# Starting the first two pick groups inside the query-projection loop: new ring-slot order, earlier top-k, and deferred modulation columns

A Trainium2 kernel in raw Bass, reviewed for correctness before it was run.

## The reference

~~~python
import jax, jax.numpy as jnp
from jax import lax
import numpy as np
D_MODEL = 1024
BATCH = 1
SEQ = 256
DEPTH = 2
HEAD_DIM = 64
BLOCK = 128
SWA_Q_HEADS = 8
SWA_KV_HEADS = 2
SWA_GROUP = SWA_Q_HEADS // SWA_KV_HEADS
SWA_WINDOW = 128
SB_HEADS = 8
ROPE_THETA = 10000.0
SWA_WIDTH = SWA_Q_HEADS * HEAD_DIM
SWA_KV_WIDTH = SWA_KV_HEADS * HEAD_DIM
SB_WIDTH = SB_HEADS * HEAD_DIM
N_BRANCHES = 2
OFF_K_SWA = SWA_WIDTH
OFF_V_SWA = OFF_K_SWA + SWA_KV_WIDTH
OFF_Q_SB = OFF_V_SWA + SWA_KV_WIDTH
OFF_K_SB = OFF_Q_SB + SB_WIDTH
OFF_V_SB = OFF_K_SB + SB_WIDTH
OFF_GATE_SWA = OFF_V_SB + SB_WIDTH
OFF_GATE_SB = OFF_GATE_SWA + D_MODEL
IN_COLS = OFF_GATE_SB + D_MODEL
IN_SPLITS = (OFF_K_SWA, OFF_V_SWA, OFF_Q_SB, OFF_K_SB, OFF_V_SB, OFF_GATE_SWA, OFF_GATE_SB)
PEER_HEADS = 8
PEER_NKEYS = 128
PEER_EXPERTS = PEER_NKEYS * PEER_NKEYS
PEER_TOPK = 16
PEER_QDIM = 256
PEER_HALF = PEER_QDIM // 2
PEER_CHUNK = 128
N_MOD = 6
NORM_EPS = 1e-6
NEG_INF = -1e30
kernel_name = "hybrid_swa_stickbreak_peer_adaln"
def rms_norm(x, g):
    x32 = x.astype(jnp.float32)
    y = x32 * lax.rsqrt(jnp.mean(x32 * x32, axis=-1, keepdims=True) + NORM_EPS)
    return (y * g.astype(jnp.float32)).astype(x.dtype)
def apply_rope(x, positions):
    dh = x.shape[-1]
    half = dh // 2
    inv_freq = jnp.power(ROPE_THETA, -jnp.arange(half, dtype=jnp.float32) * (2.0 / dh))
    ang = positions.astype(jnp.float32)[..., None] * inv_freq
    cos = jnp.cos(ang)[:, :, None, :]
    sin = jnp.sin(ang)[:, :, None, :]
    x32 = x.astype(jnp.float32)
    x1, x2 = x32[..., :half], x32[..., half:]
    return jnp.concatenate([x1 * cos - x2 * sin, x2 * cos + x1 * sin], axis=-1).astype(x.dtype)
def sliding_window_attention(q, k, v, sinks):
    B, S = q.shape[0], q.shape[1]
    nb = S // BLOCK
    qb = q.reshape(B, nb, BLOCK, SWA_KV_HEADS, SWA_GROUP, HEAD_DIM)
    def banded(t):
        tb = t.reshape(B, nb, BLOCK, SWA_KV_HEADS, HEAD_DIM)
        prev = jnp.pad(tb, ((0, 0), (1, 0), (0, 0), (0, 0), (0, 0)))[:, :-1]
        return jnp.concatenate([prev, tb], axis=2)
    kw, vw = banded(k), banded(v)
    scores = jnp.einsum('bnqhgd,bnkhd->bnhgqk', qb, kw).astype(jnp.float32) * (HEAD_DIM ** -0.5)
    qi = jnp.arange(BLOCK)[:, None] + BLOCK
    kj = jnp.arange(2 * BLOCK)[None, :]
    diff = qi - kj
    in_window = (diff >= 0) & (diff < SWA_WINDOW)
    key_abs = jnp.arange(nb)[:, None] * BLOCK - BLOCK + kj
    valid = in_window[None] & (key_abs >= 0)[:, None, :]
    scores = jnp.where(valid[None, :, None, None], scores, NEG_INF)
    sink = jnp.broadcast_to(
        sinks.astype(jnp.float32).reshape(1, 1, SWA_KV_HEADS, SWA_GROUP, 1, 1),
        scores.shape[:-1] + (1,))
    probs = jax.nn.softmax(jnp.concatenate([scores, sink], axis=-1), axis=-1)[..., :-1]
    out = jnp.einsum('bnhgqk,bnkhd->bnqhgd', probs.astype(v.dtype), vw)
    return out.reshape(B, S, SWA_WIDTH)
def stick_breaking_attention(q, k, v):
    B, S = q.shape[0], q.shape[1]
    nb = S // BLOCK
    qb = q.reshape(B, nb, BLOCK, SB_HEADS, HEAD_DIM).transpose(1, 0, 3, 2, 4)
    kt = k.transpose(0, 2, 1, 3)
    vt = v.transpose(0, 2, 1, 3)
    kpos = jnp.arange(S)
    def one_block(args):
        q_blk, blk = args
        z = jnp.einsum('bhqd,bhkd->bhqk', q_blk, kt).astype(jnp.float32) * (HEAD_DIM ** -0.5)
        qpos = blk * BLOCK + jnp.arange(BLOCK)
        strict = kpos[None, :] < qpos[:, None]
        log_1m = jnp.where(strict, jax.nn.log_sigmoid(-z), 0.0)
        between = lax.cumsum(log_1m, axis=3, reverse=True) - log_1m
        attn = jnp.where(strict, jnp.exp(jax.nn.log_sigmoid(z) + between), 0.0)
        return jnp.einsum('bhqk,bhkd->bhqd', attn.astype(vt.dtype), vt)
    out = lax.map(one_block, (qb, jnp.arange(nb)))
    return out.transpose(1, 0, 3, 2, 4).reshape(B, S, SB_WIDTH)
def peer_ffn(h, w_q, sub_keys, u, v):
    B, S, D = h.shape
    q = (h @ w_q).reshape(B, S, PEER_HEADS, 2, PEER_HALF)
    sk = jnp.einsum('bshpd,hpnd->bshpn', q, sub_keys).astype(jnp.float32)
    top_s, top_i = lax.top_k(sk, PEER_TOPK)
    n_cand = PEER_TOPK * PEER_TOPK
    cand_s = (top_s[..., 0, :, None] + top_s[..., 1, None, :]).reshape(B, S, PEER_HEADS, n_cand)
    cand_i = (top_i[..., 0, :, None] * PEER_NKEYS + top_i[..., 1, None, :]).reshape(B, S, PEER_HEADS, n_cand)
    best_s, best_pos = lax.top_k(cand_s, PEER_TOPK)
    expert_idx = jnp.take_along_axis(cand_i, best_pos, axis=-1)
    gates = jax.nn.softmax(best_s, axis=-1)
    n_sel = PEER_HEADS * PEER_TOPK
    nc = (B * S) // PEER_CHUNK
    h_c = h.reshape(nc, PEER_CHUNK, D)
    idx_c = expert_idx.reshape(nc, PEER_CHUNK, n_sel)
    g_c = gates.astype(h.dtype).reshape(nc, PEER_CHUNK, n_sel)
    def chunk(args):
        hc, ic, gc = args
        act = jax.nn.gelu(jnp.einsum('tkd,td->tk', jnp.take(u, ic, axis=0), hc), approximate=False)
        return jnp.einsum('tk,tkd->td', gc * act, jnp.take(v, ic, axis=0))
    return lax.map(chunk, (h_c, idx_c, g_c)).reshape(B, S, D)
def setup_inputs(seed: int = 0) -> dict:
    key = jax.random.key(seed)
    ks = jax.random.split(key, 20)
    f32 = jnp.float32
    d = D_MODEL
    x = jax.random.normal(ks[0], (BATCH, SEQ, d), f32)
    c = jax.random.normal(ks[1], (BATCH, d), f32)
    offsets = jax.random.randint(ks[2], (BATCH, 1), 0, 512, dtype=jnp.int32)
    positions = (offsets + jnp.arange(SEQ, dtype=jnp.int32)[None, :]).astype(jnp.int32)
    ada_w = jax.random.normal(ks[3], (DEPTH, d, N_MOD * d), f32) * d ** -0.5
    ada_b = jax.random.normal(ks[4], (DEPTH, N_MOD * d), f32) * 0.02
    norm1_g = 1.0 + 0.02 * jax.random.normal(ks[5], (DEPTH, d), f32)
    w_in = jax.random.normal(ks[6], (DEPTH, d, IN_COLS), f32) * d ** -0.5
    swa_sinks = jax.random.normal(ks[7], (DEPTH, SWA_Q_HEADS), f32) * 0.5
    w_branch_swa = jax.random.normal(ks[8], (DEPTH, SWA_WIDTH, d), f32) * SWA_WIDTH ** -0.5
    w_branch_sb = jax.random.normal(ks[9], (DEPTH, SB_WIDTH, d), f32) * SB_WIDTH ** -0.5
    w_out = jax.random.normal(ks[10], (DEPTH, d, d), f32) * d ** -0.5
    norm2_g = 1.0 + 0.02 * jax.random.normal(ks[11], (DEPTH, d), f32)
    peer_wq = jax.random.normal(ks[12], (DEPTH, d, PEER_HEADS * PEER_QDIM), f32) * d ** -0.5
    peer_subkeys = jax.random.normal(ks[13], (DEPTH, PEER_HEADS, 2, PEER_NKEYS, PEER_HALF), f32) * PEER_HALF ** -0.5
    peer_u = jax.random.normal(ks[14], (DEPTH, PEER_EXPERTS, d), f32) * d ** -0.5
    peer_v = jax.random.normal(ks[15], (DEPTH, PEER_EXPERTS, d), f32) * PEER_HEADS ** -0.5
    final_g = 1.0 + 0.02 * jax.random.normal(ks[16], (d,), f32)
    return {"x": x, "c": c, "positions": positions, "ada_w": ada_w, "ada_b": ada_b,
            "norm1_g": norm1_g, "w_in": w_in, "swa_sinks": swa_sinks,
            "w_branch_swa": w_branch_swa, "w_branch_sb": w_branch_sb, "w_out": w_out,
            "norm2_g": norm2_g, "peer_wq": peer_wq, "peer_subkeys": peer_subkeys,
            "peer_u": peer_u, "peer_v": peer_v, "final_g": final_g}
def reference(x, c, positions, ada_w, ada_b, norm1_g, w_in, swa_sinks, w_branch_swa, w_branch_sb,
              w_out, norm2_g, peer_wq, peer_subkeys, peer_u, peer_v, final_g):
    B, S = x.shape[0], x.shape[1]
    c_act = jax.nn.silu(c)
    for l in range(DEPTH):
        mod = c_act @ ada_w[l] + ada_b[l]
        shift1, scale1, gate1, shift2, scale2, gate2 = [m[:, None, :] for m in jnp.split(mod, N_MOD, axis=-1)]
        h = rms_norm(x, norm1_g[l]) * (1.0 + scale1) + shift1
        proj = h @ w_in[l]
        q_a, k_a, v_a, q_b, k_b, v_b, g_a, g_b = jnp.split(proj, IN_SPLITS, axis=-1)
        q_a = apply_rope(q_a.reshape(B, S, SWA_Q_HEADS, HEAD_DIM), positions)
        k_a = apply_rope(k_a.reshape(B, S, SWA_KV_HEADS, HEAD_DIM), positions)
        y_a = sliding_window_attention(q_a, k_a, v_a.reshape(B, S, SWA_KV_HEADS, HEAD_DIM), swa_sinks[l])
        y_b = stick_breaking_attention(q_b.reshape(B, S, SB_HEADS, HEAD_DIM),
                                       k_b.reshape(B, S, SB_HEADS, HEAD_DIM),
                                       v_b.reshape(B, S, SB_HEADS, HEAD_DIM))
        merged = (jax.nn.sigmoid(g_a) * (y_a @ w_branch_swa[l])
                  + jax.nn.sigmoid(g_b) * (y_b @ w_branch_sb[l]))
        x = x + gate1 * (merged @ w_out[l])
        h2 = rms_norm(x, norm2_g[l]) * (1.0 + scale2) + shift2
        x = x + gate2 * peer_ffn(h2, peer_wq[l], peer_subkeys[l], peer_u[l], peer_v[l])
    return rms_norm(x, final_g)
_drawn_inputs = setup_inputs
def setup_inputs(seed=0):
    import zlib
    import numpy as np
    out = dict(_drawn_inputs(seed))
    spreads = {}
    factors = {'swa_sinks': 5.8, 'final_g': 2.815}
    for name, (base, spread) in spreads.items():
        noise = np.random.default_rng([zlib.crc32(name.encode()), seed]).standard_normal(out[name].shape)
        drawn = base * np.exp(spread * noise) if base else spread * noise
        out[name] = __import__('jax').numpy.asarray(drawn.astype(out[name].dtype))
    for name, factor in factors.items():
        out[name] = (out[name] * factor).astype(out[name].dtype)
    return out
~~~

## The kernel before

This version passed the check below.

Parts that the change does not touch are left out, as marked.

~~~python
from contextlib import ExitStack
import numpy as np
import concourse.bass as bass
from concourse import mybir
F32 = mybir.dt.float32
F32R = mybir.dt.float32r
BF16 = mybir.dt.bfloat16
I32 = mybir.dt.int32
U32 = mybir.dt.uint32
ACT = mybir.ActivationFunctionType
ALU = mybir.AluOpType
AX = mybir.AxisListType
P = 128
D = 1024
KD = D // P
T = 256
TT = T // P
HD = 64
CH = KD * P
RAW = 4
W = 4
AHEAD = 3
POOL_LOW = 2
N_QA, N_V, N_QB, N_G, N_BR, N_OUT, N_WQ = 5, 5, 8, 16, 8, 8, 16
SPLITS = N_QA + N_V + N_QB + N_G + N_BR + N_OUT + N_WQ
N_ADA, N_ADA1 = 48, 16
N_ADA2 = N_ADA - N_ADA1
ADA_FIRST = (0, 1, 2, 3, 4, 7, 9)
ADA_HEADS = len(ADA_FIRST)
ADA_STEPS = tuple(range(24))
ADA_BR = (1, 3, 5)
ADA_OUT = ADA_HEADS + len(ADA_STEPS) + len(ADA_BR)
ADA_WQ = (0, 0, 4, 5, 10, 11)
TOPK_WQ = ((1, 0, 0), (2, 0, 1), (3, 0, 2), (3, 0, 3), (6, 1, 0), (7, 1, 1), (8, 1, 2), (9, 1, 3),
           (12, 2, 0), (12, 2, 1), (13, 2, 2), (13, 2, 3))
LOOK = 3
EXP_WQ = 6
SA = 4
AP = 2
AB = SA // AP
M_QA = 0
M_V = M_QA + N_QA
M_QB = M_V + N_V
M_G = M_QB + N_QB
M_BR = M_G + N_G
M_OUT = M_BR + N_BR
M_WQ = M_OUT + N_OUT
assert ADA_OUT + N_OUT + len(ADA_WQ) == N_ADA
assert N_QA == N_V and RAW == W and SPLITS % 2 == 0 and M_V % 2 == 1
E_QA = 0
E_V = E_QA + N_QA
E_QB = E_V + N_V
E_WQ = E_QB + N_QB + N_G
E_SK = E_WQ + N_WQ
EVACS = E_SK
assert EVACS % 2 == 0
HALF = 64
PAIRS = 8
SWA = 4
BLOCKS = ((0, P), (P, 384))
UNITS = 16
PICKS = 16
SLOTS = UNITS * PICKS
RING = 14
LATE = 6
RING_BIG = RING - LATE
DIAGS = 8
GROUP = 4
ROW = 2 * D
EXPERTS = 128 * 128
SHORT = [(n, n + 2) for n in range(SLOTS - PICKS, SLOTS - 2, 2)] + [(SLOTS - 2, SLOTS - 1), (SLOTS - 1, SLOTS)]
GROUP_OF = [(n, n + GROUP) for n in range(0, SLOTS - PICKS, GROUP)] + SHORT
GROUPS = len(GROUP_OF)
EARLY = SLOTS // TT + 16
C_ID, C_TRI, C_ROT = 0, 128, 256
C_SWB = 384
C_SBB = C_SWB + 384
C_ONE = C_SBB + 384
C_IOTA = C_ONE + P
C_MISC = C_IOTA + 128
NCONST = C_MISC + 4
B_QK = 0
B_VT = B_QK + 13 * T
B_GT = B_VT + TT * 640
B_Y = B_GT + 16 * T
B_MG = B_Y + KD * T
B_AT = B_MG + KD * T
RU = 8
B_SQ = B_GT
B_ADA0 = B_SQ + 8 * T
B_H = B_Y
HB = HALF * T
B_QP = RING_BIG * ROW
QP = 4
B_SKV = B_QP + QP * T
B_Q = B_SKV + 16 * 256
B_SUB = 2 * HB - 16 * P
B_RMS = B_SUB - T
B_ADA = B_RMS - SA * CH
K_CUT, K_VAL, K_CAND, K_CCUT, K_REC, K_BEST8, K_POS = 0, 128, 160, 416, 672, 736, 752
K_BEST = 768
K_RECS = K_BEST + 256
K_PRES = K_RECS + 64
K_EXP = K_PRES + 32
K_SUM = K_EXP + 256
Q_DIAG = B_Q
Q_IDX = Q_DIAG + DIAGS * P
Q_DOT = Q_IDX + SLOTS
Q_ACT = Q_DOT + SLOTS
Q_NEG = Q_ACT + SLOTS
B_TK = Q_NEG + UNITS
B_CACT = max(B_AT + RU * 4 * 384, B_TK + K_SUM + 32)
B_SMALL = B_CACT + D
assert B_SMALL + 184 <= B_ADA
assert B_MG + 14 * CH <= B_CACT and B_ADA0 + 2 * CH <= B_Y and B_CACT + D <= B_ADA and 2 * CH == ROW
B_YT0 = B_QP
B_YT1 = B_SKV
B_OUT0 = B_SKV + D
B_SQT = B_QP
NEG = -1e30
LOWEST = -3.0e38
# ... lines 122 to 124 left out
PI_DOWN = 3.1415925
ROUND = 12582912.0
def constants():
# ... lines 128 to 137 left out
    c[:, C_SWB + P:C_SWB + P + T] = np.where((diff >= 0) & (diff < 128), 0.0, NEG)
    before = np.where(a[:, None] < a[None, :], 0.0, NEG)
    c[:, C_SBB:C_SBB + P] = before
    c[:, C_SBB + T:C_SBB + 384] = before
    c[:, C_ONE:C_ONE + P] = 1.0
    c[:, C_IOTA:C_IOTA + P] = a[None, :]
# ... lines 144 to 149 left out
def build(nc, depth, consts, stream, ada, ada_pairs, subkeys, params, xT, cB, pos, final_g, pairs, outT):
    with ExitStack() as ctx:
        def sb(name, shape, dt=F32):
            return ctx.enter_context(nc.sbuf_tensor(name, shape, dt))
        def sem(name):
            return ctx.enter_context(nc.semaphore(name))
        big = sb("big", [P, 2 * HB])
        raw = sb("raw", [P, RAW, CH])
        with nc.sbuf_tensor("wsp", [P, W, 2, CH], F32R) as wsp, nc.sbuf_tensor("hs", [P, 2, KD * T], F32R) as hs:
# ... lines 159 to 166 left out
        acc = ctx.enter_context(nc.psum_tensor("acc", [P, 2, 512], F32))
        pg = ctx.enter_context(nc.psum_tensor("pg", [P, 2, 512], F32))
        yac = ctx.enter_context(nc.psum_tensor("yac", [P, 4, 512], F32))
# ... lines 170 to 180 left out
        vtok_ready = sem("vtok_ready")
        ada_free = sem("ada_free")
        hi_done = sem("hi_done")
        split_done = sem("split_done")
        chunk_done = sem("chunk_done")
        acc_free = sem("acc_free")
        pg_free = sem("pg_free")
# ... lines 188 to 216 left out
        index_done = sem("index_done")
        row_in = [sem(f"row_in{r}") for r in range(RING)]
        h2tok_done = sem("h2tok_done")
        dot_done = sem("dot_done")
        gelu_done = sem("gelu_done")
        weight_done = sem("weight_done")
        diag_done = sem("diag_done")
        slot_done = sem("slot_done")
        gexp_done = sem("gexp_done")
        y0tok_taken = sem("y0tok_taken")
# ... lines 227 to 254 left out
        sinks = par[:, 64:72]
        def adab(g, n=CH):
            return col(B_ADA + g * CH, n)
        def ada_first(a):
            return col(B_MG + a * CH if a < 14 else B_ADA0 + (a - 14) * CH, CH)
        def qk(c):
            return col(B_QK + c * T, T)
        def vtok(t):
            return col(B_VT + t * 640, 640)
        def att(u, b):
            return col(B_AT + (u * 4 + b) * 384, 384)
        def pair(p, b):
            return col(B_AT + ((p % (RU // 2)) * 4 + b) * 768, 768).rearrange("p (a c) -> p a c", a=2)
        def both(constant):
            return constant.unsqueeze(1).to_broadcast([P, 2, 384])
        def top(base, n):
            return col(B_TK + base, n)
        def row(L, n):
            r = n % RING
            if r < RING_BIG:
                return col(r * ROW, ROW)
            r -= RING_BIG
            return late[:, nth(L, SPLITS, SPLITS + r) % W if r < W else r, :]
        def diag(n):
            return col(Q_DIAG + n % DIAGS * P, P)
        class Steps:
            def __init__(self, eng, s):
                self.eng, self.s, self.n = eng, s, 0
            def mark(self, ins):
                self.n += 1
                ins.then_inc(self.s, 1)
            def join(self):
                self.eng.wait_ge(self.s, self.n)
            def link(self, ins):
                self.mark(ins)
                self.join()
            def clear(self):
                if self.n:
                    self.join()
                    self.eng.sem_clear(self.s)
                    self.n = 0
        def nth(L, per_layer, k, i=0, per=0):
            return L * per_layer + i * per + k
        def ada_columns(L):
            return N_ADA if L + 1 < depth else N_ADA2
        def split(L, m, part, lo, hi):
            return wsp[:, nth(L, SPLITS, m) % W, part, lo:hi]
        def rows_landed(eng, L, n):
            per_layer = len(range(n % RING, SLOTS, RING))
            eng.wait_ge(row_in[n % RING], nth(L, per_layer * 16, (n // RING + 1) * 16))
        def token_half(tensor, t, k0=0, k1=KD):
            return tensor.rearrange("p (k t) -> p k t", t=T)[:, k0:k1, t * P:(t + 1) * P]
        def raw_landed(eng, L, n, i=0):
            n = nth(L, SPLITS, n, i, 4)
            eng.wait_ge(landed[n % RAW], (n // RAW + 1) * 16)
        def act_high(act, L, m, i=0):
            raw_landed(act, L, m, i)
            act.wait_ge(chunk_done, nth(L, SPLITS, m + 1, i, 4))
            nc.scalar.activation(split(L, m, 0, 0, CH), raw[:, nth(L, SPLITS, m) % RAW, :],
                                 ACT.Copy).then_inc(hi_done, 1)
        def dve_low(dve, L, m, i=0):
            dve.wait_ge(hi_done, nth(L, SPLITS, m + 1, i, 4))
            nc.vector.tensor_tensor(split(L, m, 1, 0, CH), raw[:, nth(L, SPLITS, m) % RAW, :],
                                    split(L, m, 0, 0, CH).bitcast(F32),
                                    ALU.subtract).then_inc(split_done, 1)
        def chunk_split(pe, L, m, i=0):
            pe.wait_ge(split_done, nth(L, SPLITS, m + 1, i, 4))
        def chunk_used(eng, L, m, i=0):
            eng.wait_ge(chunk_done, nth(L, SPLITS, W + m + 1, i, 4))
        TERMS = ((0, 1), (1, 0), (0, 0))
        def product(pe, out, m, k0=0, k1=KD, L=None, source=None):
            mm = None
            for k in range(k0, k1):
                if source is not None:
                    pe.wait_ge(src_done, nth(L, 4 * KD, source * KD + k + 1))
                for n, (a, b) in enumerate(TERMS):
                    mm = pe.matmul(out, split(L, m, a, k * P, (k + 1) * P), hs[:, b, k * T:(k + 1) * T],
                                   start=(k == k0 and n == 0), stop=(k == k1 - 1 and n == 2))
# ... lines 333 to 335 left out
        def _(sp):
# ... lines 337 to 339 left out
            def load(n, L, i, per):
                n = nth(L, SPLITS, n, i, per)
                sp.dma_start(raw[:, n % RAW, :], stream[n, :, :]).then_inc(landed[n % RAW], 16)
            def load_next(L, n, i=0, per=4):
                sp.wait_ge(split_done, nth(L, SPLITS, n - RAW + 1, i, per))
                load(n, L, i, per)
            def load_first(k):
# ... lines 347 to 364 left out
            for L in range(depth):
                for n in range(RAW, SPLITS):
                    load_next(L, n)
                    if L and n == M_QB:
                        sp.dma_start(col(B_SUB, 2 * CH), subkeys[L, :, :]).then_inc(subkeys_in, 16)
                if L + 1 < depth:
                    load_next(L, SPLITS)
                    load_next(L, SPLITS + 1)
                    sp.wait_ge(topk_done, (L + 1) * UNITS)
                    sp.dma_start(par[:, :], params[L + 1, :, :]).then_inc(params_in, 16)
                    rows_landed(sp, L, SLOTS - 1)
                    load_next(L, SPLITS + 2)
                    load_next(L, SPLITS + 3)
            sp.wait_ge(out0_done, 1)
            sp.dma_start(outT[0, :, :], col(B_OUT0, KD * P)).then_inc(out_stored, 16)
# ... lines 380 to 385 left out
        def _(pe):
            pe.sem_inc(chunk_done, W)
            def ssq(norm):
                for k in range(KD):
# ... lines 390 to 393 left out
            def ssq_half(L, t):
                for k in range(KD):
                    if t == 0 and k == 0:
                        pe.wait_ge(sq0_done, L + 1)
                    elif t == 1 and k % 4 == 0:
                        pe.wait_ge(sq1_done, 2 * L + k // 4 + 1)
                    mm = pe.matmul(yac[:, 1, t * P:(t + 1) * P], ones, col(B_SQT + k * P, P),
                                   start=(k == 0), stop=(k == KD - 1))
                mm.then_inc(ssq_done if t == 1 else ssq0_done, 1)
            def turn(L, t, source):
                for k in range(KD):
                    if t == 0 and k == 0:
                        pe.wait_ge(y0tok_taken, L + 1)
                    elif t == 1 and k % 4 == 0:
                        pe.wait_ge(ytok_taken[k // 4], L + 1)
                    mm = pe.transpose(pg[:, k // 4, k % 4 * P:(k % 4 + 1) * P], col(source + k * P, P), ident)
# ... lines 410 to 413 left out
            def by_features(L, m, e, i=0, source=None):
                pe.wait_ge(acc_free, nth(L, EVACS, e + 1, i, 4))
                chunk_split(pe, L, m, i)
                product(pe, acc[:, e % 2, 0:T], m, L=L, source=source).then_inc(chunk_done, 1)
            def first_two(L, m, e, source):
                outs = [acc[:, (e + c) % 2, 0:T] for c in range(2)]
# ... lines 420 to 428 left out
                for c in range(2):
                    for k in range(KD):
                        if c == 0:
                            pe.wait_ge(src_done, nth(L, 4 * KD, source * KD + k + 1))
                        mm = pe.matmul(outs[c], split(L, m + c, 0, k * P, (k + 1) * P), hs[:, 1, k * T:(k + 1) * T],
                                       start=False, stop=(k == KD - 1))
                    mm.then_inc(chunk_done, 1)
            def rotate(L, n):
                c = n if n < 4 else 12
# ... lines 438 to 441 left out
            def v_by_tokens(L, j):
# ... lines 443 to 445 left out
                for t in range(TT):
# ... lines 447 to 454 left out
                    else:
                        mm.then_inc(chunk_done, 2)
            def v_transposed(L):
                pe.wait_ge(acc_free, nth(L, EVACS, E_V + 3))
# ... lines 459 to 479 left out
            def pair_middle(L, p):
                pe.wait_ge(d2_done, nth(L, PAIRS, p + 1))
                if p == 0:
                    pe.wait_ge(vtok_ready, nth(L, 1, 1))
                elif p <= SWA:
                    pe.wait_ge(a2_done, nth(L, PAIRS, p))
                else:
# ... lines 487 to 521 left out
            def head_subkeys(L, h):
# ... lines 523 to 533 left out
                mm.then_inc(sk_done, 1)
            def add_pick(L, n):
                t = n // (SLOTS // TT)
                pe.wait_ge(diag_done, nth(L, SLOTS, n + 1))
                for w in range(2):
                    mm = pe.matmul(yac[:, 2 * t + w, :], diag(n), row(L, n)[:, D + w * 512:D + (w + 1) * 512],
                                   start=(n % (SLOTS // TT) == 0), stop=(n % (SLOTS // TT) == SLOTS // TT - 1))
                    if n == SLOTS - 1 and w == 0:
                        mm.then_inc(half_done, 1)
                mm.then_inc(slot_done, 1)
            pe.wait_ge(con_in, 32)
            for L in range(depth):
# ... lines 546 to 567 left out
                for i in range(N_BR // 4):
                    for c in range(4):
                        chunk_split(pe, L, M_BR + c, i)
                        pe.wait_ge(pg_free, nth(L, N_BR + N_OUT, c + 1, i, 4))
                        first = None if c else 1
                        product(pe, pg[:, c % 2, 0:T], M_BR + c, 0, 4, L, first)
                        product(pe, pg[:, c % 2, T:2 * T], M_BR + c, 4, 8, L, first).then_inc(chunk_done, 1)
                for i in range(N_OUT // 4):
                    for c in range(4):
                        chunk_split(pe, L, M_OUT + c, i)
                        pe.wait_ge(pg_free, nth(L, N_BR + N_OUT, N_BR + c + 1, i, 4))
                        product(pe, pg[:, c % 2, 0:T], M_OUT + c, L=L,
                                source=None if c else 2).then_inc(chunk_done, 1)
                ssq(nth(L, 2, 2))
                first_two(L, M_WQ, E_WQ, 3)
                head_subkeys(L, 0)
                for c in range(2, N_WQ):
                    by_features(L, M_WQ + c, E_WQ + c)
                    if c >= 4 and c % 2 == 0:
                        head_subkeys(L, c // 2 - 1)
                    if c == 7:
                        h2_by_tokens(0)
                head_subkeys(L, 7)
                pe.wait_ge(acc_free, nth(L, EVACS, EVACS + 2))
                h2_by_tokens(1)
                for n in range(SLOTS):
                    add_pick(L, n)
                    if n == EARLY:
                        turn(L, 0, B_YT0)
                    if n == EARLY + 24:
                        ssq_half(L, 0)
                turn(L, 1, B_YT1)
                ssq_half(L, 1)
        @block.scalar
        def _(act):
            a = Steps(act, act_step)
            act.sem_inc(acc_free, 2)
            nc_act = nc.scalar
            def squares(k0, k1):
                for k in range(k0, k1):
                    nc_act.activation(col(B_SQ + k * T, T), x[:, k * T:(k + 1) * T], ACT.Square).then_inc(sq_done, 1)
            def root(norm):
                if norm % 2 == 0 or norm == 1:
                    act.preload_act_table(ACT.Sqrt)
# ... lines 612 to 620 left out
            def out_square(L, c):
                act.wait_ge(pg_free, nth(L, N_BR + N_OUT, 2 + N_BR + c + 1))
                squares(c, c + 1)
            def store(L, m, e, dst, i=0):
# ... lines 625 to 633 left out
            def pair_a1(L, p):
                act.wait_ge(d1_done, nth(L, PAIRS, p + 1))
                s = st[:, p % 4, :]
                if p < SWA:
                    for b, (lo, hi) in enumerate(BLOCKS):
                        for w in range(2):
                            n = 2 * b + w
# ... lines 641 to 662 left out
            def pick_exp(L, u):
# ... lines 664 to 666 left out
                act.preload_act_table(ACT.Gelu)
            def pick_gelu(L, g):
                act.wait_ge(dot_done, nth(L, GROUPS, g + 1))
                n, end = GROUP_OF[g]
                nc_act.activation(col(Q_ACT + n, end - n), col(Q_DOT + n, end - n),
                                  ACT.Gelu).then_inc(gelu_done, 1)
            def pick_diag(L, g):
                act.wait_ge(weight_done, nth(L, GROUPS, g + 1))
                for n in range(*GROUP_OF[g]):
                    if n >= DIAGS:
                        act.wait_ge(slot_done, nth(L, SLOTS, n - DIAGS + 1))
                    nc_act.activation(diag(n), ident, ACT.Copy, scale=col(Q_ACT + n)).then_inc(diag_done, 1)
            act.wait_ge(c_in, 16)
# ... lines 680 to 683 left out
            for L in range(depth):
# ... lines 685 to 736 left out
                for k in range(KD):
                    act.wait_ge(pg_free, nth(L, N_BR + N_OUT, 2 + k + 1))
                    nc_act.activation(hs[:, 0, k * T:(k + 1) * T], col(B_MG + k * T, T),
                                      ACT.Copy).then_inc(src_hi, 1)
                for c in range(N_OUT):
                    act_high(act, L, M_OUT + c + AHEAD)
                    if c:
                        out_square(L, c - 1)
                out_square(L, N_OUT - 1)
                root(nth(L, 2, 2))
                modulated(L, 1)
                a.clear()
                for c in range(N_WQ):
                    if M_WQ + c + AHEAD < SPLITS:
                        act_high(act, L, M_WQ + c + AHEAD)
                    store(L, M_WQ + c, E_WQ + c, col(B_QP + c % QP * T, T))
                    if c == 1:
                        store_subkeys(L, 0)
                    if c >= 4 and c % 2 == 0:
                        store_subkeys(L, c // 2 - 1)
                    if c == EXP_WQ:
                        pick_exp(L, 0)
                store_subkeys(L, 7)
                for g in range(GROUPS):
                    pick_gelu(L, g)
                    pick_diag(L, g)
                    if g == EARLY // GROUP - 2:
                        act.wait_ge(slot_done, nth(L, SLOTS, SLOTS // TT))
                        nc_act.activation(col(B_YT0, D), yac[:, 0:2, :], ACT.Copy).then_inc(y0tok_taken, 1)
                    if g == EARLY // GROUP + 4:
                        act.wait_ge(x0_taken, L + 1)
                        nc_act.activation(col(B_SQT, KD * P).rearrange("p (k t) -> p k t", t=P),
                                          token_half(x[:, :], 0), ACT.Square).then_inc(sq0_done, 1)
                    if L + 1 < depth and GROUP_OF[g][1] == SLOTS - 6:
                        act.wait_ge(slot_done, nth(L, SLOTS, SLOTS - 8))
                        act_high(act, L + 1, 0)
                        act_high(act, L + 1, 1)
                    if g == EARLY // GROUP + 8:
                        act.preload_act_table(ACT.Sqrt)
                        act.wait_ge(ssq0_done, L + 1)
                        nc_act.activation(rms[:, 0:P], yac[:, 1, 0:P], ACT.Sqrt, bias=eps,
                                          scale=1.0 / D).then_inc(rms0_done, 1)
                    if g % 4 == 0 and g // 4 + 1 < UNITS:
                        pick_exp(L, g // 4 + 1)
                act.preload_act_table(ACT.Sqrt)
                act.wait_ge(half_done, L + 1)
                nc_act.activation(col(B_YT1, D // 2), yac[:, 2, :], ACT.Copy).then_inc(ytok_taken[0], 1)
                for w in range(2):
                    act.wait_ge(x1_taken, 2 * L + w + 1)
                    nc_act.activation(col(B_SQT + w * 4 * P, 4 * P).rearrange("p (k t) -> p k t", t=P),
                                      token_half(x[:, :], 1, 4 * w, 4 * w + 4), ACT.Square).then_inc(sq1_done, 1)
                a.clear()
            root(2 * depth + 1)
        @block.vector
        def _(dve):
# ... lines 792 to 829 left out
            def ada_column(w, out):
                return v.tensor_tensor_reduce(w, w, cact, 1.0, 0.0, ALU.mult, ALU.add, out)
            def ada_next(L, a):
                if a >= ada_columns(L):
                    return
                dve.wait_ge(ada_in[a // AP % AB], nth(L, N_ADA // SA * 16, (a // SA + 1) * 16))
                out = mod[:, N_ADA1 + a:N_ADA1 + a + 1] if a < N_ADA2 else modn[:, a - N_ADA2:a - N_ADA2 + 1]
                ada_column(adab(a % SA), out).then_inc(ada_free, 1)
            def rope(L, n):
                c = n if n < 4 else 12
# ... lines 840 to 844 left out
            def pair_d1(L, p):
                dve.wait_ge(sc_done, nth(L, PAIRS, p + 1))
                z, s = pg[:, :, 0:384], st[:, p % 4, :]
                if p < SWA:
                    d.link(v.scalar_tensor_tensor(pair(p, 0), z, HD ** -0.5, both(con[:, C_SWB:C_SWB + 384]),
                                                  ALU.mult, ALU.add))
                    for b, (lo, hi) in enumerate(BLOCKS):
                        d.mark(v.tensor_reduce(s[:, 2 * b:2 * b + 2], pair(p, 0)[:, :, lo:hi], AX.X, ALU.max))
                    d.join()
                    v.scalar_tensor_tensor(s[:, 4:8].rearrange("p (b a) -> p b a", a=2),
# ... lines 855 to 860 left out
            def pair_d2(L, p):
                dve.wait_ge(a1_done, nth(L, PAIRS, p + 1))
                s = st[:, p % 4, :]
                if p < SWA:
                    d.link(v.tensor_tensor(s[:, 16:20], s[:, 8:12], s[:, 12:16], ALU.add))
                    d.link(v.reciprocal(s[:, 20:24], s[:, 16:20]))
                    for b, (lo, hi) in enumerate(BLOCKS):
                        w = pair(p, 1)[:, :, lo:hi]
                        ins = v.tensor_tensor(w, w, s[:, 20 + 2 * b:22 + 2 * b].unsqueeze(2).to_broadcast(
                            [P, 2, hi - lo]), ALU.mult)
                    ins.then_inc(d2_done, 1)
                else:
                    v.scalar_tensor_tensor(pair(p, 3), pair(p, 0), 0.0, pair(p, 1), ALU.max,
                                           ALU.add).then_inc(d2_done, 1)
            def pair_d3(L, p):
                dve.wait_ge(b_done, nth(L, PAIRS, p + 1))
                v.tensor_tensor(pair(p, 3), pair(p, 0), yac[:, 0:2, 0:384], ALU.subtract).then_inc(d3_done, 1)
            def pair_out(L, p):
                dve.wait_ge(av_done, nth(L, PAIRS, p + 1))
                v.tensor_copy(col(B_Y + p * T, T), yac[:, 2 + p % 2, 0:T]).then_inc(y_taken, 1)
            def top16(values, cut, best, index):
                d.link(v.max(best[:, 0:8], values))
                d.mark(v.max_index(index[:, 0:8], best[:, 0:8], values))
                d.link(v.match_replace(cut, best[:, 0:8], values, LOWEST))
                d.link(v.max(best[:, 8:16], cut))
                d.link(v.max_index(index[:, 8:16], best[:, 8:16], cut))
            def scores_in(L, h):
# ... lines 888 to 936 left out
            def add_half(t, k):
                xc = x[:, k * T + t * P:k * T + (t + 1) * P]
                return v.scalar_tensor_tensor(xc, pg[:, k // 4, k % 4 * P:(k % 4 + 1) * P],
                                              mod[:, 40 + k:41 + k], xc, ALU.mult, ALU.add)
            def pick_dots(L, g):
                for n in range(*GROUP_OF[g]):
                    t = n // (SLOTS // TT)
                    if n % (SLOTS // TT) == 0:
                        dve.wait_ge(h2tok_done, nth(L, TT, t + 1))
                    rows_landed(dve, L, n)
# ... lines 947 to 949 left out
                ins.then_inc(dot_done, 1)
            def unit_gates(L, u):
                dve.wait_ge(gexp_done, nth(L, UNITS, u + 1))
                d.link(v.reciprocal(top(K_SUM + 16 + u, 1), top(K_SUM + u, 1)))
                d.link(v.tensor_scalar(top(K_EXP + 16 * u, 16), top(K_EXP + 16 * u, 16), top(K_SUM + 16 + u, 1), None,
                                       ALU.mult))
            def pick_weights(L, g):
                dve.wait_ge(gelu_done, nth(L, GROUPS, g + 1))
                n, end = GROUP_OF[g]
                a = col(Q_ACT + n, end - n)
                v.tensor_tensor(a, a, top(K_EXP + n, end - n), ALU.mult).then_inc(weight_done, 1)
# ... lines 961 to 971 left out
            d.link(v.tensor_tensor(cang, cang, turns, ALU.add))
            v.tensor_scalar(cang, cang, PI_DOWN, -PI_DOWN, ALU.min, ALU.max)
            v.tensor_scalar(ang, ang, PI_DOWN, -PI_DOWN, ALU.min, ALU.max).then_inc(angle_done, 1)
            d.clear()
            dve.wait_ge(cact_ready, 1)
# ... lines 977 to 986 left out
            for L in range(depth):
# ... lines 988 to 993 left out
                for m in range(M_QB):
# ... lines 995 to 997 left out
                    if m in ADA_FIRST:
                        ada_next(L, ADA_FIRST.index(m))
                dve.wait_ge(vT_done, nth(L, 1, 1))
                v.tensor_copy(col(B_VT, TT * 640).rearrange("p (t f) -> p t f", t=TT)[:, :, 0:P],
# ... lines 1002 to 1004 left out
                for s in range(N_QB + N_G):
# ... lines 1006 to 1012 left out
                    if s in ADA_STEPS:
                        ada_next(L, ADA_HEADS + ADA_STEPS.index(s))
                    if s % 2 == 0 and 0 <= (s - 2) // 2 < PAIRS:
                        pair_d2(L, (s - 2) // 2)
                source_low(L, 1, B_Y)
                dve.wait_ge(acc_free, nth(L, EVACS, E_WQ + 2))
                dve.wait_ge(ada_free, nth(L, N_ADA, 24))
                d.link(v.tensor_tensor(mod[:, N_ADA1:40], mod[:, N_ADA1:40], par[:, N_ADA1:40], ALU.add))
                d.link(v.scalar_tensor_tensor(gs[:, KD:2 * KD], mod[:, 32:40], 1.0, par[:, 56:64],
                                              ALU.add, ALU.mult))
                d.clear()
                for i in range(N_BR // 4):
                    for c in range(4):
                        dve_low(dve, L, M_BR + c + AHEAD, i)
                        if 4 * i + c in ADA_BR:
                            ada_next(L, ADA_HEADS + len(ADA_STEPS) + ADA_BR.index(4 * i + c))
                        chunk_used(dve, L, M_BR + c, i)
                        dve.wait_ge(sig_done, nth(L, N_BR, c + 1, i, 4))
# ... lines 1031 to 1033 left out
                        d.link(v.tensor_tensor(gb, gb, pg[:, c % 2, T:2 * T], ALU.mult))
                        v.tensor_tensor(big[:, bass.ds(nth(i, 4 * T, B_MG + c * T), T)], ga, gb,
                                        ALU.add).then_inc(pg_free, 1)
                    d.clear()
                source_low(L, 2, B_MG)
                for c in range(N_OUT):
                    dve_low(dve, L, M_OUT + c + AHEAD)
                    ada_next(L, ADA_OUT + c)
                    chunk_used(dve, L, M_OUT + c)
                    xc = x[:, c * T:(c + 1) * T]
                    v.scalar_tensor_tensor(xc, pg[:, c % 2, 0:T], mod[:, 16 + c:17 + c],
                                           xc, ALU.mult, ALU.add).then_inc(pg_free, 1)
                source(L, 3, 1)
                for c in range(N_WQ):
                    if M_WQ + c + AHEAD < SPLITS:
                        dve_low(dve, L, M_WQ + c + AHEAD)
                    for n, step in enumerate(ADA_WQ):
                        if step == c:
                            ada_next(L, N_ADA - len(ADA_WQ) + n)
                    for step, u, part in TOPK_WQ:
                        if step == c:
                            if part == 0:
                                scores_in(L, u)
                            topk_part(L, u, part)
                dve.wait_ge(ada_free, nth(L, N_ADA, ada_columns(L)))
                d.link(v.tensor_tensor(mod[:, 40:48], mod[:, 40:48], par[:, 40:48], ALU.add))
                d.clear()
                for u in range(UNITS):
                    unit_gates(L, u)
                    for q, g in enumerate(g for g in range(GROUPS) if GROUP_OF[g][0] // PICKS == u):
                        pick_dots(L, g)
                        if u + LOOK < UNITS:
                            if q == 0 and u + LOOK < 8:
                                scores_in(L, u + LOOK)
                            topk_part(L, u + LOOK, q)
                        pick_weights(L, g)
                        if g == EARLY // GROUP + 2:
                            dve.wait_ge(y0T_done, L + 1)
                            for k in range(KD):
                                ins = add_half(0, k)
                            ins.then_inc(x0_taken, 1)
                        if g == EARLY // GROUP + 10:
                            dve.wait_ge(rms0_done, L + 1)
                            d.link(v.reciprocal(rms[:, 0:P], rms[:, 0:P]))
                            if L + 1 == depth:
                                dve.wait_ge(gain_in, 16)
                                final_half(0, B_OUT0, out0_done)
                        if L + 1 < depth:
                            if GROUP_OF[g] == SHORT[0]:
                                next_mods(L + 1)
                            if GROUP_OF[g][1] == SLOTS - 4:
                                dve_low(dve, L + 1, 0)
                                dve_low(dve, L + 1, 1)
                    d.clear()
                dve.wait_ge(slot_done, nth(L, SLOTS, SLOTS))
                v.tensor_copy(col(B_YT1 + D // 2, D // 2), yac[:, 3, :]).then_inc(ytok_taken[1], 1)
                for w in range(2):
                    dve.wait_ge(yT_done, nth(L, 2, w + 1))
                    for k in range(4 * w, 4 * w + 4):
                        ins = add_half(1, k)
                    ins.then_inc(x1_taken, 1)
                d.clear()
            inverse(2 * depth + 1)
            final_half(1, B_H, xn_done)
        @block.gpsimd
        def _(pool):
            g = nc.gpsimd
            for L in range(depth):
                def load_ada(a):
                    n = L * N_ADA + a
                    if n >= SA:
                        pool.wait_ge(ada_free, n - SA + AP)
                    pool.dma_start(adab(a % SA, AP * CH), ada_pairs[n // AP, :, :]).then_inc(
                        ada_in[a // AP % AB], 16)
                if L == 0:
                    pool.wait_ge(first_ada_in[KD - 1], 32)
                for a in range(0, ada_columns(L), AP):
                    load_ada(a)
                def gather(n):
                    if RING_BIG <= n < RING_BIG + W:
                        pool.wait_ge(chunk_done, (L + 1) * SPLITS + n - RING_BIG + 1)
                    if n == RING_BIG + W:
                        pool.wait_ge(h2tok_done, L * TT + TT)
                    if n >= RING:
                        pool.wait_ge(slot_done, L * SLOTS + n - RING + 1)
                    g.indirect_dma_start(row(L, n), None, pairs,
                                         bass.IndirectOffsetOnAxis(ap=col(Q_IDX + n).bitcast(U32), axis=0)).then_inc(
                        row_in[n % RING], 16)
                for n in range(SLOTS):
                    if n % PICKS == 0:
                        pool.wait_ge(index_done, L * UNITS + n // PICKS + 1)
                    gather(n)
def to_stream(w):
    depth, rows, cols = w.shape
    assert rows == D
    return w.reshape(depth, KD, P, cols // P, P).transpose(0, 3, 2, 1, 4).reshape(depth, cols // P, P, CH)
def kernel(x, c, positions, ada_w, ada_b, norm1_g, w_in, swa_sinks, w_branch_swa, w_branch_sb,
           w_out, norm2_g, peer_wq, peer_subkeys, peer_u, peer_v, final_g):
    import concourse.bacc as bacc
    from concourse.bass_utils import run_bass_kernel_spmd as run
    arr = np.asarray
    x, c, positions = arr(x), arr(c), arr(positions)
    w_in, ada_w, ada_b = arr(w_in), arr(ada_w), arr(ada_b)
    depth = w_in.shape[0]
    f32 = np.float32
    heads = np.arange(8).reshape(2, 4).T.ravel()
# ... lines 1140 to 1153 left out
    sub = np.ascontiguousarray(sub.reshape(depth, 2, P, CH).transpose(0, 2, 1, 3)).reshape(depth, P, 2 * CH)
    ada = np.ascontiguousarray(ada_w.reshape(depth, D, N_ADA, P).transpose(0, 2, 3, 1).reshape(-1, P, CH))
    whole = np.zeros((depth * SPLITS, P, CH), f32)
    stream = whole.reshape(depth, SPLITS, P, CH)
    branch = np.concatenate([arr(w_branch_swa)[:, swa_cols], arr(w_branch_sb)], 1)
    for m, w in ((M_QA, w_in[:, :, order]), (M_QB, w_in[:, :, both]), (M_G, w_in[:, :, gates]), (M_BR, branch),
# ... lines 1160 to 1178 left out
    aps = [nc.dram_tensor(k, v.shape, mybir.dt.from_np(v.dtype), kind="ExternalInput").ap()
           for k, v in arrays.items()]
    out = nc.dram_tensor("outT", (TT, P, KD * P), F32, kind="ExternalOutput").ap()
# ... lines 1182 to 1185 left out
~~~

## The change

The change overlaps the start of the PEER expert picks with the tail of the `M_WQ` projection. Groups 0 and 1 (picks 0 to 7) now run their dots, gelu, weights, diagonals and accumulating matmuls between chunks 8 and 13, so their ring rows come free earlier. A `SLOT_OF`/`USES` table replaces `n % RING`, so that picks 8 to 11 reuse rows 0 to 3 before the rows in the weight buffers are available. Unit 0 and 1 top-k moves earlier, and the last four modulation columns of the next layer move to unit 13 to free the vector engine.

~~~diff
--- before.py
+++ after.py
@@ -29,11 +29,17 @@
 ADA_HEADS = len(ADA_FIRST)
 ADA_STEPS = tuple(range(24))
 ADA_BR = (1, 3, 5)
 ADA_OUT = ADA_HEADS + len(ADA_STEPS) + len(ADA_BR)
-ADA_WQ = (0, 0, 4, 5, 10, 11)
-TOPK_WQ = ((1, 0, 0), (2, 0, 1), (3, 0, 2), (3, 0, 3), (6, 1, 0), (7, 1, 1), (8, 1, 2), (9, 1, 3),
-           (12, 2, 0), (12, 2, 1), (13, 2, 2), (13, 2, 3))
+ADA_WQ = (0, 0)
+ADA_UNIT = 13
+TOPK_WQ = ((1, 0, 0), (1, 0, 1), (2, 0, 2), (2, 0, 3), (4, 1, 0), (4, 1, 1), (5, 1, 2), (6, 1, 3),
+           (9, 2, 0), (9, 2, 1), (11, 2, 2), (11, 2, 3))
+DOTS_WQ = (8, 10)
+GATES_WQ = (9, 11)
+GELU_WQ = (9, 11)
+DIAG_WQ = (10, 12)
+PICKS_WQ = (11, 13)
 LOOK = 3
 EXP_WQ = 6
 SA = 4
 AP = 2
@@ -44,9 +50,9 @@
 M_G = M_QB + N_QB
 M_BR = M_G + N_G
 M_OUT = M_BR + N_BR
 M_WQ = M_OUT + N_OUT
-assert ADA_OUT + N_OUT + len(ADA_WQ) == N_ADA
+assert ADA_OUT + N_OUT + len(ADA_WQ) + 4 == N_ADA
 assert N_QA == N_V and RAW == W and SPLITS % 2 == 0 and M_V % 2 == 1
 E_QA = 0
 E_V = E_QA + N_QA
 E_QB = E_V + N_V
@@ -63,8 +69,11 @@
 SLOTS = UNITS * PICKS
 RING = 14
 LATE = 6
 RING_BIG = RING - LATE
+CYCLE = [0, 1, 2, 3, 8, 9, 4, 5, 6, 7, 10, 11, 12, 13]
+SLOT_OF = list(range(RING_BIG)) + [CYCLE[n % RING] for n in range(SLOTS - RING_BIG)]
+USES = [[n for n in range(SLOTS) if SLOT_OF[n] == r] for r in range(RING)]
 DIAGS = 8
 GROUP = 4
 ROW = 2 * D
 EXPERTS = 128 * 128
@@ -269,9 +278,9 @@
             return constant.unsqueeze(1).to_broadcast([P, 2, 384])
         def top(base, n):
             return col(B_TK + base, n)
         def row(L, n):
-            r = n % RING
+            r = SLOT_OF[n]
             if r < RING_BIG:
                 return col(r * ROW, ROW)
             r -= RING_BIG
             return late[:, nth(L, SPLITS, SPLITS + r) % W if r < W else r, :]
@@ -299,10 +308,10 @@
             return N_ADA if L + 1 < depth else N_ADA2
         def split(L, m, part, lo, hi):
             return wsp[:, nth(L, SPLITS, m) % W, part, lo:hi]
         def rows_landed(eng, L, n):
-            per_layer = len(range(n % RING, SLOTS, RING))
-            eng.wait_ge(row_in[n % RING], nth(L, per_layer * 16, (n // RING + 1) * 16))
+            uses = USES[SLOT_OF[n]]
+            eng.wait_ge(row_in[SLOT_OF[n]], nth(L, len(uses) * 16, (uses.index(n) + 1) * 16))
         def token_half(tensor, t, k0=0, k1=KD):
             return tensor.rearrange("p (k t) -> p k t", t=T)[:, k0:k1, t * P:(t + 1) * P]
         def raw_landed(eng, L, n, i=0):
             n = nth(L, SPLITS, n, i, 4)
@@ -586,12 +595,16 @@
                     if c >= 4 and c % 2 == 0:
                         head_subkeys(L, c // 2 - 1)
                     if c == 7:
                         h2_by_tokens(0)
+                    for g, step in enumerate(PICKS_WQ):
+                        if step == c:
+                            for n in range(*GROUP_OF[g]):
+                                add_pick(L, n)
                 head_subkeys(L, 7)
                 pe.wait_ge(acc_free, nth(L, EVACS, EVACS + 2))
                 h2_by_tokens(1)
-                for n in range(SLOTS):
+                for n in range(GROUP_OF[len(PICKS_WQ)][0], SLOTS):
                     add_pick(L, n)
                     if n == EARLY:
                         turn(L, 0, B_YT0)
                     if n == EARLY + 24:
@@ -755,21 +768,28 @@
                     if c >= 4 and c % 2 == 0:
                         store_subkeys(L, c // 2 - 1)
                     if c == EXP_WQ:
                         pick_exp(L, 0)
+                    for g, step in enumerate(GELU_WQ):
+                        if step == c:
+                            pick_gelu(L, g)
+                    for g, step in enumerate(DIAG_WQ):
+                        if step == c:
+                            pick_diag(L, g)
                 store_subkeys(L, 7)
                 for g in range(GROUPS):
-                    pick_gelu(L, g)
-                    pick_diag(L, g)
+                    if g >= len(DIAG_WQ):
+                        pick_gelu(L, g)
+                        pick_diag(L, g)
                     if g == EARLY // GROUP - 2:
                         act.wait_ge(slot_done, nth(L, SLOTS, SLOTS // TT))
                         nc_act.activation(col(B_YT0, D), yac[:, 0:2, :], ACT.Copy).then_inc(y0tok_taken, 1)
                     if g == EARLY // GROUP + 4:
                         act.wait_ge(x0_taken, L + 1)
                         nc_act.activation(col(B_SQT, KD * P).rearrange("p (k t) -> p k t", t=P),
                                           token_half(x[:, :], 0), ACT.Square).then_inc(sq0_done, 1)
                     if L + 1 < depth and GROUP_OF[g][1] == SLOTS - 6:
-                        act.wait_ge(slot_done, nth(L, SLOTS, SLOTS - 8))
+                        act.wait_ge(slot_done, nth(L, SLOTS, max(USES[RING_BIG][-1], USES[RING_BIG + 1][-1]) + 1))
                         act_high(act, L + 1, 0)
                         act_high(act, L + 1, 1)
                     if g == EARLY // GROUP + 8:
                         act.preload_act_table(ACT.Sqrt)
@@ -1048,26 +1068,37 @@
                     if M_WQ + c + AHEAD < SPLITS:
                         dve_low(dve, L, M_WQ + c + AHEAD)
                     for n, step in enumerate(ADA_WQ):
                         if step == c:
-                            ada_next(L, N_ADA - len(ADA_WQ) + n)
+                            ada_next(L, ADA_OUT + N_OUT + n)
+                    if c == DOTS_WQ[0]:
+                        unit_gates(L, 0)
+                    for g, step in enumerate(DOTS_WQ):
+                        if step == c:
+                            pick_dots(L, g)
+                    for g, step in enumerate(GATES_WQ):
+                        if step == c:
+                            pick_weights(L, g)
                     for step, u, part in TOPK_WQ:
                         if step == c:
                             if part == 0:
                                 scores_in(L, u)
                             topk_part(L, u, part)
-                dve.wait_ge(ada_free, nth(L, N_ADA, ada_columns(L)))
+                dve.wait_ge(ada_free, nth(L, N_ADA, N_ADA2))
                 d.link(v.tensor_tensor(mod[:, 40:48], mod[:, 40:48], par[:, 40:48], ALU.add))
                 d.clear()
                 for u in range(UNITS):
-                    unit_gates(L, u)
+                    if u:
+                        unit_gates(L, u)
                     for q, g in enumerate(g for g in range(GROUPS) if GROUP_OF[g][0] // PICKS == u):
-                        pick_dots(L, g)
+                        if g >= len(DOTS_WQ):
+                            pick_dots(L, g)
                         if u + LOOK < UNITS:
                             if q == 0 and u + LOOK < 8:
                                 scores_in(L, u + LOOK)
                             topk_part(L, u + LOOK, q)
-                        pick_weights(L, g)
+                        if g >= len(GATES_WQ):
+                            pick_weights(L, g)
                         if g == EARLY // GROUP + 2:
                             dve.wait_ge(y0T_done, L + 1)
                             for k in range(KD):
                                 ins = add_half(0, k)
@@ -1078,9 +1109,12 @@
                             if L + 1 == depth:
                                 dve.wait_ge(gain_in, 16)
                                 final_half(0, B_OUT0, out0_done)
                         if L + 1 < depth:
+                            if u == ADA_UNIT:
+                                ada_next(L, N_ADA - 4 + q)
                             if GROUP_OF[g] == SHORT[0]:
+                                dve.wait_ge(ada_free, nth(L, N_ADA, N_ADA))
                                 next_mods(L + 1)
                             if GROUP_OF[g][1] == SLOTS - 4:
                                 dve_low(dve, L + 1, 0)
                                 dve_low(dve, L + 1, 1)
@@ -1109,17 +1143,19 @@
                     pool.wait_ge(first_ada_in[KD - 1], 32)
                 for a in range(0, ada_columns(L), AP):
                     load_ada(a)
                 def gather(n):
-                    if RING_BIG <= n < RING_BIG + W:
-                        pool.wait_ge(chunk_done, (L + 1) * SPLITS + n - RING_BIG + 1)
-                    if n == RING_BIG + W:
+                    r = SLOT_OF[n]
+                    before = USES[r].index(n) - 1
+                    if before >= 0:
+                        pool.wait_ge(slot_done, L * SLOTS + USES[r][before] + 1)
+                    elif RING_BIG <= r < RING_BIG + W:
+                        pool.wait_ge(chunk_done, (L + 1) * SPLITS + r - RING_BIG + 1)
+                    elif r >= RING_BIG + W:
                         pool.wait_ge(h2tok_done, L * TT + TT)
-                    if n >= RING:
-                        pool.wait_ge(slot_done, L * SLOTS + n - RING + 1)
                     g.indirect_dma_start(row(L, n), None, pairs,
                                          bass.IndirectOffsetOnAxis(ap=col(Q_IDX + n).bitcast(U32), axis=0)).then_inc(
-                        row_in[n % RING], 16)
+                        row_in[SLOT_OF[n]], 16)
                 for n in range(SLOTS):
                     if n % PICKS == 0:
                         pool.wait_ge(index_done, L * UNITS + n // PICKS + 1)
                     gather(n)
~~~

## The check

The check is the build for the chip, then a run in the instruction-level simulator with its race detector on. The run must end, and the outputs must be finite and agree with the reference within bounds. The ways it can end:

A. it passes
B. a data race: two accesses to the same memory (SBUF, PSUM or DRAM) that nothing orders, a PSUM bank conflict among them
C. a semaphore race: a wait that different increments can meet, or an increment or clear that is not ordered with a wait and can change what the wait sees
D. deadlock or hang: instructions wait on each other for ever, whether the build finds the cycle, the simulator stops, or the run times out
E. NaN or inf turns up in an output or on the way
F. wrong values: finite, but they differ from the reference by more than the check allows
G. a read of memory that was never written or still holds another tile's data, or an access out of bounds
H. the build refuses the kernel: no space, an operand or instruction that the hardware rules do not allow, or a check of the builder such as low-precision accumulation
I. the chip stops the program with an error

## The review, before the run

**Ring table.** `SLOT_OF` is 0..7, then `CYCLE` from n = 8. Picks 8–11 use rows 0–3, 12–13 use 8–9, 14–17 use 4–7, 18–19 use 10–11, and 20–21 use 12–13. From n = 22 each row repeats every 14 picks. `gather` waits on `slot_done` for the previous use. The first uses of rows 8–11 wait on `chunk_done`, and rows 12–13 on `h2tok_done`. `rows_landed` counts with the same `USES`. The DVE's in-place use of a row reaches `slot_done` through gelu, weight and diagonal. Safe.

**Interleave in the projection loop.**
- DVE c=8 dots(0) needs `h2tok_done` from PE c=7 and rows 0–3.
- ACT c=9 gelu(0) follows, then DVE c=9 weights(0), ACT c=10 diag(0) and PE c=11 picks 0–3.
- Group 1 goes DVE 10, ACT 11, DVE 11, ACT 12, PE 13.
- `dve_low` comes first in each DVE trip, so PE chunk 11 is split before dots(0) can block. No cycle here.

**Modulation columns.** 7 + 24 + 3 + 8 + 2 = 44 columns are consumed by c=0. The Pool's last load waits for `ada_free` 44, so the remaining four columns fit the four `B_ADA` slots and the gathers can start. Unit 13 has four groups and consumes 44–47. `next_mods` now waits for 48. `mod[:, 40:48]` needs only 32. Safe.

**Diagonals and tables.** Picks 0–7 use eight distinct diagonals. `pick_exp` leaves Gelu loaded, and the later stores are Copy.

**PSUM.** Early picks write `yac[:, 0:2]` while `head_subkeys` 5–7 are still to come. The body of `head_subkeys` is not shown. If it used banks 0 or 1, its output would collide with the open accumulation. Banks 2 and 3 would be fine. This stays a residual doubt.

**Hand-over of rows 8 and 9 to the next layer's weights.** This place deserves the least trust. The ACT loop still enters the block at `GROUP_OF[g][1] == SLOTS - 6`, which is group (248, 250). It has then issued diagonals 0..249 and no more. The wait is now `max(USES[RING_BIG][-1], USES[RING_BIG + 1][-1]) + 1`.

Row 8 sits at `CYCLE` index 4, so its picks are 12 + 14k and the last is 12 + 14·17 = 250. Row 9's last is 251. The wait is therefore for `slot_done` 252.

Under the old `n % RING` the last uses were 246 and 247. The wait was 248, which the already issued diagonals satisfied.

Now `add_pick(250)` must first pass `pe.wait_ge(diag_done, nth(L, SLOTS, n + 1))`, which is 251. Only ACT increments `diag_done`, in `pick_diag` of group (250, 252), and that comes after the blocked wait in ACT's program. `slot_done` is incremented only by `add_pick`, so it stops at 250.

The other engines follow:
- ACT waits for PE, and PE waits for ACT.
- DVE stops in `pick_weights` of group (250, 252) on `gelu_done`.
- Pool runs out of gathers and then waits on later work.

With depth 2 the branch `L + 1 < depth` is taken in layer 0, so the block is always reached. The wait value is right for protecting the buffer, but its position is two picks too early. The block would have to follow diag (250, 252), and the DVE `dve_low` at end 252 needs to come after it without closing a new cycle.

**Numerics.** Accumulation order and terms are unchanged. `start` is still set only at picks 0 and 128.

Chances: A 3%, B 4%, C 1%, D 89%, E 0.5%, F 1%, G 0.5%, H 0.5%, I 0.5%.

Forecast: D.

## The result

The version deadlocked.

~~~text
DeadlockException: Deadlock detected!
simulate(): machine quiescent with 52 timeline(s) still parked — deadlock:
  core 0 I-10755: parked on SemWait { wait: SyncWait { sync_type: semaphore, id: 175, ant_name: Some("gelu_done"), wait_mode: sem_ge_imm, wait_value: Some(66), wait_reg: None }, receive_overhead_ns: 7 }
  core 0 I-10757: parked on DeviceAcquire { device: Engine { engine: DVE, component: WAIT_STAGE }, role: OTHER, parts: DeviceParts { mask: 65535, mode: 0 } }
  core 0 I-10759: parked on DeviceAcquire { device: Engine { engine: DVE, component: WAIT_STAGE }, role: OTHER, parts: DeviceParts { mask: 65535, mode: 0 } }
  core 0 I-10761: parked on DeviceAcquire { device: Engine { engine: DVE, component: WAIT_STAGE }, role: OTHER, parts: DeviceParts { mask: 65535, mode: 0 } }
  core 0 I-10763: parked on DeviceAcquire { device: Engine { engine: DVE, component: WAIT_STAGE }, role: OTHER, parts: DeviceParts { mask: 65535, mode: 0 } }
  core 0 I-10765: parked on DeviceAcquire { device: Engine { engine: DVE, component: WAIT_STAGE }, role: OTHER, parts: DeviceParts { mask: 65535, mode: 0 } }
  core 0 I-10767: parked on DeviceAcquire { device: Engine { engine: DVE, component: WAIT_STAGE }, role: OTHER, parts: DeviceParts { mask: 65535, mode: 0 } }
  core 0 I-10769: parked on DeviceAcquire { device: Engine { engine: DVE, component: WAIT_STAGE }, role: OTHER, parts: DeviceParts { mask: 65535, mode: 0 } }
  core 0 I-10771: parked on DeviceAcquire { device: Engine { engine: DVE, component: WAIT_STAGE }, role: OTHER, parts: DeviceParts { mask: 65535, mode: 0 } }
  core 0 I-13975: parked on SemWait { wait: SyncWait { sync_type: semaphore, id: 123, ant_name: Some("ada_free"), wait_mode: sem_ge_imm, wait_value: Some(50), wait_reg: None }, receive_overhead_ns: 8 }
  core 0 I-15402: parked on DeviceAcquire { device: Engine { engine: DVE, component: ISSUE_QUEUE }, role: OTHER, parts: DeviceParts { mask: 65535, mode: 0 } }
  core 0 I-215: parked on SemWait { wait: SyncWait { sync_type: semaphore, id: 125, ant_name: Some("split_done"), wait_mode: sem_ge_imm, wait_value: Some(67), wait_reg: None }, receive_overhead_ns: 0 }
  core 0 I-3180: parked on DeviceAcquire { device: Engine { engine: PE, component: WAIT_STAGE }, role: OTHER, parts: DeviceParts { mask: 65535, mode: 0 } }
  core 0 I-3180: parked on SemWait { wait: SyncWait { sync_type: semaphore, id: 177, ant_name: Some("diag_done"), wait_mode: sem_ge_imm, wait_value: Some(251), wait_reg: None }, receive_overhead_ns: 29 }
  core 0 I-3181: parked
~~~

## The repair

A later version passed the same check. Against the failing version:

~~~diff
--- before.py
+++ after.py
@@ -65,19 +65,21 @@
 SWA = 4
 BLOCKS = ((0, P), (P, 384))
 UNITS = 16
 PICKS = 16
 SLOTS = UNITS * PICKS
 RING = 14
 LATE = 6
 RING_BIG = RING - LATE
 CYCLE = [0, 1, 2, 3, 8, 9, 4, 5, 6, 7, 10, 11, 12, 13]
-SLOT_OF = list(range(RING_BIG)) + [CYCLE[n % RING] for n in range(SLOTS - RING_BIG)]
+SLOT_OF = list(range(RING_BIG)) + [r for n, r in sorted(
+    (RING_BIG + CYCLE.index(r) + RING * t - (min(t, 4) if r in (8, 9) else 0), r)
+    for r in range(RING) for t in range(SLOTS // RING + 2))][:SLOTS - RING_BIG]
 USES = [[n for n in range(SLOTS) if SLOT_OF[n] == r] for r in range(RING)]
 DIAGS = 8
 GROUP = 4
 ROW = 2 * D
 EXPERTS = 128 * 128
 SHORT = [(n, n + 2) for n in range(SLOTS - PICKS, SLOTS - 2, 2)] + [(SLOTS - 2, SLOTS - 1), (SLOTS - 1, SLOTS)]
 GROUP_OF = [(n, n + GROUP) for n in range(0, SLOTS - PICKS, GROUP)] + SHORT
 GROUPS = len(GROUP_OF)
 EARLY = SLOTS // TT + 16
~~~

## Why

**The fault.** Two lines fail together. The new order places the last uses of rows 8 and 9 too late. The wait derived from them stays at its old place in the scalar engine's program.

`SLOT_OF` gives pick n ≥ 8 the row `CYCLE[(n - 8) % 14]`. Row 8 has index 4 and row 9 has index 5. Their picks are 12 + 14k and 13 + 14k, so the last ones are 250 and 251. The line `max(USES[RING_BIG][-1], USES[RING_BIG + 1][-1]) + 1` is therefore 252. Under `n % RING` the last uses were 246 and 247, and the wait was `SLOTS - 8` = 248.

The groups are 60 of four picks, then `SHORT`. Group 64 is (248, 250) and group 65 is (250, 252). The block is entered at `GROUP_OF[g][1] == SLOTS - 6`, which is group 64.

**Order in the code.**
- The scalar engine, in trip 64, issues diagonals 248 and 249. It then waits for `slot_done` 252. `pick_gelu` and `pick_diag` of group 65 come after that wait.
- The tensor engine, in `add_pick(250)`, waits for `diag_done` 251. Only `pick_diag` of group 65 raises it so far. `slot_done` comes only from `add_pick`, so it stops at 250.

The scalar engine waits for the tensor engine's picks 250 and 251. The tensor engine waits for a diagonal that stands behind the scalar engine's wait.

**The message.**
- `diag_done` 251 is pick 250 in layer 0.
- `gelu_done` 66 is the vector engine in `pick_weights` of group 65.
- `split_done` 67 fits the sync engine in layer 1's first `load_next`: 66 + 4 - 4 + 1. It needs `dve_low(dve, L + 1, 0)`, which comes after that `pick_weights`.
- `ada_free` 50 fits the Pool loading layer 1's column 4: 48 + 4 - 4 + 2. The Pool had passed `ada_free` 48, so the four deferred columns were done. The last three waits are consequences.

**The repair.** Only `SLOT_OF` changes. The subtracted `min(t, 4)` lowers the sort key of rows 8 and 9 by one more per cycle, up to four, so they move to earlier places in the cycle. A tie in the sort goes to the lower row number. From t = 4 on a cycle therefore begins 0, 8, 1, 9, 2, 3. Row 8 then falls on pick 9 + 14t and row 9 on 11 + 14t. At t = 17 these are 247 and 249.

The unchanged wait line now evaluates to 250. That needs `add_pick(249)`, hence `diag_done` 250. The scalar engine has already issued that diagonal in trip 64, so the wait can be met.

This is a cure. The wait still covers the last read of both rows before `act_high` writes there, and gathers, row addresses and `rows_landed` all follow the same table.

The early groups, the top-k schedule, the `ADA_UNIT` columns, the `ada_free` waits and the `gather` rewrite are not touched by the repair. They have no part in the cycle.

Another repair is to enter the scalar block at group 65, where diagonals 250 and 251 precede the wait. The vector engine's `dve_low` stands after `pick_weights` of that group, so the printed code shows no new cycle. Not run.

**Not settled.** The printed part of the message does not show the scalar engine's own wait. Its value of 252 is computed from the code.

## On a chip

Yes: the same in-order programs would stop on a chip, because no increment of `slot_done` or `diag_done` can arrive, and the run would end in a timeout. This rests on the code and on the Trainium skill's "Debugging Trainium Hangs", which names an unsatisfiable set of semaphore waits as a cause of hangs; it was not run on a chip.

## The review in hindsight

The review was right, and for the right cause. The deciding step was to turn the symbolic wait into a number, "The wait is therefore for `slot_done` 252", and to set it against what the scalar engine had issued by then: "It has then issued diagonals 0..249 and no more."

The comparison with the old values, last uses 246 and 247 against a wait of 248, showed that the position had been safe because the old order put the last uses early enough. The message confirms the tensor engine at `diag_done` 251, the vector engine at the gelu of group (250, 252), and a Pool that is past its gathers.

One phrase is narrower than the outcome: "The block would have to follow diag (250, 252)". The repair left the block where it was and moved the last uses of rows 8 and 9 to picks 247 and 249 instead.

The doubt over `yac` banks 0 and 1 rested on lines left out; the repaired version, with the same early picks, passed the check.

## What to carry to other kernels

When a buffer rotation is reordered, recompute the last use of every buffer that is handed over to another purpose, and compare it with the place in each engine's program where the hand-over waits. A wait whose value is derived correctly from a table can still stand before the instruction that makes the value reachable. For each such wait, list what the waiting engine has issued by then and check whether the other engine's way to the value needs anything that the waiting engine issues later, directly or through a third engine.
